# A change to a kernel

A Trainium2 kernel in raw Bass. Each change is traced through the code before it is run; then its result is given, and at the end why.

## The inputs

From the reference program:

~~~python
D_MODEL = 1024
BATCH = 1
SEQ = 1024
DEPTH = 1
CHUNK = 64
HEAD_DIM = 64
A_Q_HEADS = 8
A_KV_HEADS = 2
A_GROUP = A_Q_HEADS // A_KV_HEADS
A_WINDOW = 128
A_BAND = A_WINDOW // CHUNK
B_HEADS = 8
B_LEFT_CHUNKS = 8
B_BAND = B_LEFT_CHUNKS + 1
B_REL_CLIP = 256
T5_BUCKETS = 32
T5_MAX_DIST = 128
D_FF = 4 * D_MODEL
EPS = 1e-6
SCALE = HEAD_DIM ** -0.5
NEG = -1e30
A_Q_W = A_Q_HEADS * HEAD_DIM
A_KV_W = A_KV_HEADS * HEAD_DIM
B_W = B_HEADS * HEAD_DIM
MIX_W = A_Q_W + B_W
IN_W = A_Q_W + 2 * A_KV_W + 3 * B_W
kernel_name = "hybrid_swa_sink_chunked_relbias_block"
_drawn_inputs = setup_inputs
def setup_inputs(seed: int = 0) -> dict:
    key = jax.random.key(seed)
    ks = jax.random.split(key, 14)
    f32 = jnp.float32
    nrm = lambda k, shp, sc: jax.random.normal(k, shp, f32) * sc
    return {
        "x": nrm(ks[0], (BATCH, SEQ, D_MODEL), 1.0),
        "w_in": nrm(ks[1], (DEPTH, D_MODEL, IN_W), D_MODEL ** -0.5),
        "b_in": nrm(ks[2], (DEPTH, IN_W), 0.02),
        "w_out": nrm(ks[3], (DEPTH, MIX_W, D_MODEL), MIX_W ** -0.5),
        "sinks": nrm(ks[4], (DEPTH, A_Q_HEADS), 0.5),
        "t5_bias": nrm(ks[5], (T5_BUCKETS, A_Q_HEADS), 0.2),
        "rel_table": nrm(ks[6], (DEPTH, 2 * B_REL_CLIP + 1, B_HEADS), 0.2),
        "g_pre_mix": 1.0 + nrm(ks[7], (DEPTH, D_MODEL), 0.05),
        "g_post_mix": 1.0 + nrm(ks[8], (DEPTH, D_MODEL), 0.05),
        "g_pre_mlp": 1.0 + nrm(ks[9], (DEPTH, D_MODEL), 0.05),
        "g_post_mlp": 1.0 + nrm(ks[10], (DEPTH, D_MODEL), 0.05),
        "w_up": nrm(ks[11], (DEPTH, D_MODEL, D_FF), D_MODEL ** -0.5),
        "w_down": nrm(ks[12], (DEPTH, D_FF, D_MODEL), D_FF ** -0.5),
    }
def setup_inputs(seed=0):
    import zlib
    import numpy as np
    out = dict(_drawn_inputs(seed))
    spreads = {}
    factors = {'sinks': 8.0}
    for name, (base, spread) in spreads.items():
        noise = np.random.default_rng([zlib.crc32(name.encode()), seed]).standard_normal(out[name].shape)
        drawn = base * np.exp(spread * noise) if base else spread * noise
        out[name] = __import__('jax').numpy.asarray(drawn.astype(out[name].dtype))
    for name, factor in factors.items():
        out[name] = (out[name] * factor).astype(out[name].dtype)
    return out
~~~

## The kernel

This version passes the check below. Parts that the changes do not touch are left out, as marked.

~~~python
import math
from contextlib import ExitStack
import numpy as np
import concourse.bass as bass
from concourse import mybir
P = 128
D = 1024
SEQ = 1024
T = SEQ // P
KT = D // P
HD = 64
FF = 4 * D
CHUNK = 64
EPS = 1e-6
SCALE = HD ** -0.5
NEG = -1e30
NPROJ = 18
AK, AV, BV, BQ, BK = 4, 5, 6, 10, 14
FC = 256
NCH = FF // FC
A_KEYS, B_KEYS = 2, 5
LA, LB = 384, 768
UNITS = 2 * T
F32 = mybir.dt.float32
F32R = mybir.dt.float32r
ALU = mybir.AluOpType
ACT = mybir.ActivationFunctionType
def t5_runs():
    rel = np.arange(LA) - 255
    n = np.abs(rel)
    large = 8 + (np.log(np.maximum(n, 1).astype(np.float32) / np.float32(8)) / np.float32(math.log(16))
                 * np.float32(8)).astype(np.int32)
    b = np.where(rel > 0, 16, 0) + np.where(n < 8, n, np.minimum(large, 15))
    cuts = [0] + [j for j in range(1, LA) if b[j] != b[j - 1]] + [LA]
    return [(cuts[r], cuts[r + 1], int(b[cuts[r]])) for r in range(len(cuts) - 1)]
def build(nc, x, w_in, b_in, w_out, sinks, t5, rel, g_pre_mix, g_post_mix, g_pre_mlp, g_post_mlp,
          w_up, w_down, out):
    ctx = ExitStack()
    base = -(-nc.sbuf_base // 64) * 64
    def sb(name, kb, shape, dt=F32):
        return nc.alloc_sbuf_tensor_at(name, shape, dt, offset=base + int(kb * 1024))
    def sem(name):
        return ctx.enter_context(nc.semaphore(name))
    with ctx:
# ... lines 45 to 50 left out
        h1_lo = sb("h1_lo", 128, [P, KT, SEQ], F32R)
        relrow = sb("relrow", 172, [8, 520])
        brow = sb("brow", 175, [8, LB])
        t5row = sb("t5row", 178, [8, 32])
        arow = sb("arow", 179, [8, LA])
        wo_hi = sb("wo_hi", 0, [P, KT, D], F32R)
        wo_lo = sb("wo_lo", 32, [P, KT, D], F32R)
        qst = sb("qst", 96, [P, 2, 2, SEQ])
        vst = sb("vst", 112, [P, 2, T, P])
        bias = sb("bias", 120, [P, 2, 2, B_KEYS * P])
        prob_a = sb("prob_a", 130, [P, 4, A_KEYS * P])
        prob_b = sb("prob_b", 130, [P, 3, B_KEYS * P])
        probT = sb("probT", 137.5, [P, 4, B_KEYS * P])
        v_tok = sb("v_tok", 147.5, [P, 5, T, P])
        mix = sb("mix", 168, [P, KT, SEQ])
        wo_raw = sb("wo_raw", 200, [P, D])
        h2_hi = sb("h2_hi", 64, [P, KT, SEQ], F32R)
        h2_lo = sb("h2_lo", 96, [P, KT, SEQ], F32R)
        xr = sb("xr", 128, [P, 2, D])
        hs = sb("hs", 136, [P, 2, D])
# ... lines 71 to 88 left out
        ident = sb("ident", 206.5, [P, P])
        small = sb("small", 207, [P, 160])
        bcol = small[:, 0:18]
        g1 = small[:, 18:26]
        g2 = small[:, 26:34]
        sink = small[:, 34:42]
        ss1, std1, var1, ya1, rs1 = (small[:, 42 + 8 * n:50 + 8 * n] for n in range(5))
        nmax = small[:, 82:84]
        rsum = small[:, 86:88]
        esink = small[:, 88:90]
        rinv = small[:, 90:92]
        ss2, std2, var2, ya2, rs2 = (small[:, 92 + 4 * n:96 + 4 * n] for n in range(5))
        den = small[:, 112:114]
        epsc = small[:, 114:115]
        scol = small[:, 116:134]
        pairsink = small[:, 134:138]
        spare = small[:, 138:141]
        ps = ctx.enter_context(nc.psum_tensor("ps", [P, 8, 512], F32))
        def two(b):
            return ps[:, b:b + 2, :].rearrange("p b n -> p (b n)")
        def score_bank(n, group_a):
            return ps[:, n % 4, :] if group_a else two(2 * (n % 2))
        def prob_of(n, group_a):
            return prob_a[:, n % 4] if group_a else prob_b[:, n % 3]
        def blocks(ap):
            return ap.rearrange("p (k n) -> p k n", n=P)
        bdram = nc.dram_tensor("bias_rows", (8, LA + LB), F32).ap()
        a_rep = nc.dram_tensor("bias_a_rep", (8, P, LA), F32).ap()
        b_rep = nc.dram_tensor("bias_b_rep", (8, P, LB), F32).ap()
        x1_dram = nc.dram_tensor("x1_rows", (SEQ, D), F32).ap()
# ... lines 119 to 145 left out
        s_vd = sem("v_stored_by_dve")
        s_stage = [sem(f"pair_staged{n}") for n in range(2)]
        s_zero = sem("query_zeros_ready")
        s_vst = [sem(f"pair_values_staged{n}") for n in range(2)]
        s_bl = [sem(f"bias_landed{n}") for n in range(2)]
        s_bm = sem("bias_masked")
        s_qk = sem("scores_ready")
        s_nm = sem("negmax_ready")
        s_exp = sem("exp_ready")
        s_es = sem("sink_exp_ready")
        s_den = sem("denominator_ready")
        s_ri = sem("rowsum_inverted")
        s_p = sem("probs_ready")
        s_pt = sem("probs_transposed")
        s_pta = sem("probsT_by_act")
        s_ptd = sem("probsT_by_dve")
        s_pv = sem("pv_done")
        s_mix = sem("mix_stored")
        s_wo = sem("wo_landed")
        s_wohi = sem("wo_hi_ready")
# ... lines 166 to 203 left out
        def rstd(dve, chain, done, ss, std, var, ya, rs):
            nc.vector.tensor_scalar(var, ss, 1.0 / D, EPS, ALU.mult, ALU.add).then_inc(chain, 1)
            nc.vector.reciprocal(ya, std).then_inc(chain, 1)
            dve.wait_ge(chain, done + 2)
            nc.vector.tensor_tensor(rs, ya, ya, ALU.mult).then_inc(chain, 1)
            dve.wait_ge(chain, done + 3)
            nc.vector.tensor_tensor(rs, rs, var, ALU.mult).then_inc(chain, 1)
            dve.wait_ge(chain, done + 4)
            nc.vector.tensor_scalar(rs, rs, -0.5, 1.5, ALU.mult, ALU.add).then_inc(chain, 1)
            dve.wait_ge(chain, done + 5)
            nc.vector.tensor_tensor(rs, rs, ya, ALU.mult).then_inc(chain, 1)
        STEP = 6
        block = ctx.enter_context(nc.Block())
        @block.sync
        def _(sp):
            def load_x(g):
                for t in (2 * g, 2 * g + 1):
                    sp.dma_start(x_all[:, t], x[t * P:(t + 1) * P, :]).then_inc(s_x[t], 16)
# ... lines 222 to 246 left out
            def stage_scores(p):
                s = p % 2
                for hh in range(2):
                    rows = 64 * (p // 2) if p < 4 else 64 * hh
                    sp.dma_start(qst[rows:rows + 64, s, hh],
                                 qkv[64 * hh:64 * hh + 64, p if p < 4 else BQ + p - 4]).then_inc(s_stage[s], 16)
                for hh in range(2):
                    h = 2 * (p % 4) + hh
                    rep, length, keys = (a_rep, LA, A_KEYS * P) if p < 4 else (b_rep, LB, B_KEYS * P)
                    sp.dma_start(bias[:, s, hh, 0:keys],
                                 bass.AP(rep.tensor, h * P * length + P - 1, [[length - 1, P], [1, keys]])
                                 ).then_inc(s_bl[s], 16)
            def stage_values(p):
                s, kv = p % 2, p // 2
                if p < 4:
                    for hh in range(2):
                        sp.dma_start(vst[:, s, :, 64 * hh:64 * hh + 64],
                                     v_tok[:, 0, :, 64 * kv:64 * kv + 64]).then_inc(s_vst[s], 16)
                else:
                    sp.dma_start(vst[:, s], v_tok[:, 1 + p - 4]).then_inc(s_vst[s], 16)
            sp.wait_ge(s_rep, 32)
# ... lines 268 to 276 left out
            for p in range(8):
                if p >= 4:
                    for n in range(2 * (p - 4) + 1, 2 * (p - 4) + 3):
                        sp.wait_ge(s_wolo, n)
                        if n < KT:
                            sp.dma_start(wo_raw[:], w_out[n * P:n * P + P, :]).then_inc(s_wo, 16)
                        else:
                            sp.dma_start(up_raw[:], w_up[0]).then_inc(s_up, 16)
                            sp.dma_start(gy[:], bass.AP(g_post_mix.tensor, 0, [[0, P], [1, D]])).then_inc(s_gy, 16)
# ... lines 286 to 303 left out
            def load_up(c):
                sp.wait_ge(s_uphi, c)
                sp.wait_ge(s_uplo, c)
                sp.dma_start(up_raw[:], w_up[bass.ds(c, 1)].rearrange("a p k n -> (a p) k n")).then_inc(s_up, 16)
            def load_dn(c):
                sp.wait_ge(s_dnhi, c)
                sp.wait_ge(s_dnlo, c)
                sp.dma_start(dn_raw[:], w_down[bass.ds(c, 1)].rearrange("a p k n -> (a p) k n")
                             ).then_inc(s_dn, 16)
# ... lines 313 to 332 left out
            sp.wait_ge(s_out, 16 * T)
        @block.gpsimd
        def _(pool):
            nc.gpsimd.memset(ident[:], 0.0).then_inc(s_id, 1)
            pool.wait_ge(s_id, 1)
            nc.gpsimd.affine_select(out=ident[:], in_=ident[:], compare_op=ALU.not_equal, fill=1.0, base=0,
                                    pattern=[[-1, P]], channel_multiplier=1).then_inc(s_id, 1)
            pool.wait_ge(s_tab, 32)
            for lo, hi, b in t5_runs():
                last = nc.gpsimd.tensor_scalar(arow[:, lo:hi], t5row[:, b:b + 1].to_broadcast([8, hi - lo]),
                                               -1.0, None, ALU.mult)
            last.then_inc(s_rows, 1)
            nc.gpsimd.tensor_scalar(brow[:, 0:384], relrow[:, 0:1].to_broadcast([8, 384]), -1.0, None,
                                    ALU.mult)
            nc.gpsimd.tensor_scalar(brow[:, 384:LB], relrow[:, 1:385], -1.0, None, ALU.mult
                                    ).then_inc(s_rows, 1)
            pool.wait_ge(s_proj, NPROJ)
            for p in range(8):
                s = p % 2
                if p >= 2:
                    pool.wait_ge(s_pv, UNITS * (p - 1))
                if p < 4:
                    rows = 64 - 64 * (p // 2)
                    nc.gpsimd.memset(qst[rows:rows + 64, s], 0.0).then_inc(s_zero, 1)
                else:
                    nc.gpsimd.memset(qst[64:128, s, 0], 0.0).then_inc(s_zero, 1)
                pool.wait_ge(s_bl[s], 32 * (p // 2 + 1))
                if p < 4:
                    nc.gpsimd.memset(bias[0:64, s, :, 0:64], -NEG)
                    nc.gpsimd.memset(bias[0:64, s, :, 192:256], -NEG)
                    nc.gpsimd.memset(bias[64:128, s, :, 0:128], -NEG).then_inc(s_bm, 1)
                else:
                    nc.gpsimd.memset(bias[0:64, s, :, 576:640], -NEG)
                    nc.gpsimd.memset(bias[64:128, s, :, 0:64], -NEG).then_inc(s_bm, 1)
            for t in range(T):
                s = t % 2
                pool.wait_ge(s_of, t + 1)
                pool.wait_ge(s_xf[s], 16 * (t // 2 + 1))
                nc.gpsimd.tensor_tensor(y[:, t], y[:, t], xf[:, s], ALU.add).then_inc(s_o, 1)
        @block.scalar
        def _(act):
            act.wait_ge(s_ch1, 1)
            nc.scalar.activation(spare[:, 2:3], epsc, ACT.Sqrt).then_inc(s_warm, 1)
            def sums_of_squares(g):
                for t in (2 * g, 2 * g + 1):
                    act.wait_ge(s_x[t], 16)
                    if t:
                        act.wait_ge(s_ss1, t)
                    nc.scalar.activation(two(6), x_all[:, t], ACT.Square, accum_out=ss1[:, t:t + 1]
                                         ).then_inc(s_ss1, 1)
                act.wait_ge(s_ss1, 2 * g + 2)
                nc.scalar.activation(std1[:, 2 * g:2 * g + 2], ss1[:, 2 * g:2 * g + 2], ACT.Sqrt, bias=epsc,
                                     scale=1.0 / D).then_inc(s_std1, 1)
            def h1_hi_tiles(g):
                for t in (2 * g, 2 * g + 1):
                    act.wait_ge(s_t1, t + 1)
                    nc.scalar.activation(h1_hi[:, :, t * P:(t + 1) * P], blocks(two(2 * (t % 2))), ACT.Copy
                                         ).then_inc(s_h1hi, 1)
            def win_hi_tile(s, landed):
                act.wait_ge(s_win[s], landed)
                for k in range(KT):
                    last = nc.scalar.activation(win_hi[:, s, k], win_raw[:, s, k], ACT.Copy, scale=g1[:, k:k + 1])
                last.then_inc(s_winhi, 1)
            sums_of_squares(0)
# ... lines 397 to 407 left out
            with act.Fori(0, NPROJ // 2 - 1) as i:
                for s in range(2):
                    act.wait_ge(s_proj, 2 * i + s + 1)
                    nc.scalar.activation(qkv[:, 2 * i + s, :], two(4 + 2 * s), ACT.Identity,
                                         bias=bcol[:, bass.ds(2 * i + s, 1)],
                                         scale=scol[:, bass.ds(2 * i + s, 1)]).then_inc(s_pev, 1)
                    win_hi_tile(s, 16 * i + 32)
            for j in range(NPROJ - 2, NPROJ):
                act.wait_ge(s_proj, j + 1)
                nc.scalar.activation(qkv[:, j, :], two(4 + 2 * (j % 2)), ACT.Identity,
                                     bias=bcol[:, j:j + 1], scale=scol[:, j:j + 1]).then_inc(s_pev, 1)
            for v in range(5):
                act.wait_ge(s_vt, 2 * v + 1)
                nc.scalar.activation(v_tok[:, v, 0:4, :].rearrange("p t d -> p (t d)"), ps[:, 2 * (v % 2), :],
                                     ACT.Copy).then_inc(s_va, 1)
            def attention(base, group_a, first_pair):
                w = A_KEYS if group_a else B_KEYS
                def exp(n):
                    t, hh = (n % UNITS) // 2, n % 2
                    c0 = (w - min(t + 1, w)) * P
                    act.wait_ge(s_nm, base + n + 1)
                    nc.scalar.activation(prob_of(n, group_a)[:, c0:w * P], prob_of(n, group_a)[:, c0:w * P], ACT.Exp,
                                         bias=nmax[:, hh:hh + 1], scale=-1.0,
                                         accum_out=rsum[:, hh:hh + 1]).then_inc(s_exp, 1)
                    if group_a:
                        nc.scalar.activation(esink[:, hh:hh + 1], pairsink[:, 2 * (n // UNITS) + hh:
                                                                           2 * (n // UNITS) + hh + 1],
                                             ACT.Exp, bias=nmax[:, hh:hh + 1], scale=-1.0).then_inc(s_es, 1)
                def store_mix(n):
                    t, hh, pair = (n % UNITS) // 2, n % 2, n // UNITS
                    if hh == 1 and t % 4 == 3:
                        g = t // 4
                        act.wait_ge(s_pv, base + n + 1)
                        nc.scalar.activation(
                            mix[:, first_pair + pair + (0 if group_a else 4), g * 512:g * 512 + 512],
                            ps[:, 6 + g, :], ACT.Copy).then_inc(s_mix, 1)
                exp(0)
                for n in range(2 * UNITS):
                    t, hh, pair = (n % UNITS) // 2, n % 2, n // UNITS
                    nk = min(t + 1, w)
                    if n + 1 < 2 * UNITS:
                        exp(n + 1)
                    act.wait_ge(s_pt, base + n + 1)
                    half = nk // 2 * P
                    nc.scalar.activation(probT[:, n % 4, half:nk * P], ps[:, 5, 0:nk * P - half], ACT.Copy
                                         ).then_inc(s_pta, 1)
                    if n >= 3:
                        store_mix(n - 3)
                    if not group_a and hh == 0:
                        kt, q = 2 * (first_pair + pair) + t // 4, t % 4
                        cols = slice(q * 256, q * 256 + 256)
                        if q == 0:
                            act.wait_ge(s_wo, 16 * (kt + 1))
                        nc.scalar.activation(wo_hi[:, kt, cols], wo_raw[:, cols], ACT.Copy).then_inc(s_wohi, 1)
                store_mix(2 * UNITS - 1)
            with act.Fori(0, 2) as i:
                attention(2 * UNITS * i, True, 2 * i)
            with act.Fori(0, 2) as i:
                attention(4 * UNITS + 2 * UNITS * i, False, 2 * i)
            def mix_hi(t, s):
                nc.scalar.activation(mixr_hi[:, s], mix[:, :, bass.ts(t, P)], ACT.Copy).then_inc(s_mh, 1)
            def h2_hi_tile(t):
                act.wait_ge(s_t2, t + 1)
                nc.scalar.activation(h2_hi[:, :, bass.ts(t, P)], blocks(two(4)), ACT.Copy).then_inc(s_h2hi, 1)
            def out_norm(t, s, between, before_h):
                act.wait_ge(s_y, t + 1)
                nc.scalar.activation(two(6), two(2 * s), ACT.Square, accum_out=ss2[:, s:s + 1]).then_inc(s_ssq, 1)
                act.wait_ge(s_ssq, 2 * t + 1)
                nc.scalar.activation(std2[:, s:s + 1], ss2[:, s:s + 1], ACT.Sqrt, bias=epsc, scale=1.0 / D
                                     ).then_inc(s_std2, 1)
                between()
                act.wait_ge(s_x1, t + 1)
                nc.scalar.activation(two(6), xr[:, s], ACT.Square, accum_out=ss2[:, 2 + s:3 + s]).then_inc(s_ssq, 1)
                act.wait_ge(s_ssq, 2 * t + 2)
                nc.scalar.activation(std2[:, 2 + s:3 + s], ss2[:, 2 + s:3 + s], ACT.Sqrt, bias=epsc, scale=1.0 / D
                                     ).then_inc(s_std2, 1)
                before_h()
                act.wait_ge(s_ch2, STEP * (2 * t + 2))
                nc.scalar.activation(hs[:, s], xr[:, s], ACT.Copy, scale=rs2[:, 2 + s:3 + s]).then_inc(s_h, 1)
            def nothing():
                pass
            def up_hi_chunk(c, dst=up_hi):
                act.wait_ge(s_up, 16 * (c + 1))
                for k in range(KT):
                    last = nc.scalar.activation(dst[:, k], up_raw[:, k], ACT.Copy, scale=g2[:, k:k + 1])
                last.then_inc(s_uphi, 1)
            act.wait_ge(s_mix, 16)
# ... lines 495 to 502 left out
                    def other_tiles():
                        mix_hi(t + 2, s)
                        h2_hi_tile(t - 2)
                    out_norm(t, s, other_tiles, nothing)
            def last_tiles():
                h2_hi_tile(T - 4)
                act.wait_ge(s_wofree, 1)
                up_hi_chunk(0)
# ... lines 511 to 513 left out
            def dn_hi_chunk(c):
                act.wait_ge(s_dn, 16 * (c + 1))
                nc.scalar.activation(dn_hi[:], dn_raw[:], ACT.Copy).then_inc(s_dnhi, 1)
            def u_hi_banks(c, slot, banks=range(4)):
                for b in banks:
                    blk, ft = b // 2, b % 2
                    act.wait_ge(s_ub, 4 * c + b + 1)
                    nc.scalar.activation(relu[:, b % 2], ps[:, b, :], ACT.Relu).then_inc(s_relu, 1)
                    act.wait_ge(s_usq, 4 * c + b + 1)
                    nc.scalar.activation(u_hi[slot][:, ft, blk * 512:blk * 512 + 512], usq[:, b % 2], ACT.Copy
                                         ).then_inc(s_uhi, 1)
# ... lines 525 to 529 left out
            def mlp_step(c, slot, last_up):
                if not isinstance(c, int) or c > 0:
                    act.wait_ge(s_d, T * c)
                dn_hi_chunk(c)
                if slot is not None:
                    u_hi_banks(c + 1, slot)
                if not last_up:
                    act.wait_ge(s_ub, 4 * (c + 2))
                    up_hi_chunk(c + 2)
# ... lines 539 to 545 left out
            for t in range(T):
# ... lines 547 to 549 left out
                act.wait_ge(s_ssf, t + 1)
                nc.scalar.activation(std1[:, t:t + 1], ss1[:, t:t + 1], ACT.Sqrt, bias=epsc, scale=1.0 / D
                                     ).then_inc(s_stdf, 1)
        @block.vector
        def _(dve):
# ... lines 555 to 559 left out
            def win_lo_tile(s, ready):
                dve.wait_ge(s_winhi, ready)
                for k in range(KT):
                    last = nc.vector.scalar_tensor_tensor(
                        out=win_lo[:, s, k], in0=win_raw[:, s, k], scalar=g1[:, k:k + 1],
                        in1=win_hi[:, s, k].bitcast(F32), op0=ALU.mult, op1=ALU.subtract)
                last.then_inc(s_winlo, 1)
            def normalize_x(g):
                two_cols = slice(2 * g, 2 * g + 2)
                dve.wait_ge(s_std1, g + 1)
                rstd(dve, s_ch1, 1 + STEP * g, ss1[:, two_cols], std1[:, two_cols], var1[:, two_cols],
                     ya1[:, two_cols], rs1[:, two_cols])
                dve.wait_ge(s_ch1, 1 + STEP * (g + 1))
                for t in (2 * g, 2 * g + 1):
                    nc.vector.tensor_scalar(x_all[:, t], x_all[:, t], rs1[:, t:t + 1], None, ALU.mult
                                            ).then_inc(s_xn, 1)
            def h1_lo_tiles(g):
                for t in (2 * g, 2 * g + 1):
                    dve.wait_ge(s_h1hi, t + 1)
                    cols = slice(t * P, (t + 1) * P)
                    nc.vector.tensor_tensor(h1_lo[:, :, cols], blocks(two(2 * (t % 2))),
                                            h1_hi[:, :, cols].bitcast(F32), ALU.subtract).then_inc(s_h1lo, 1)
# ... lines 582 to 598 left out
            for v in range(5):
                dve.wait_ge(s_vt, 2 * v + 2)
                nc.vector.tensor_copy(v_tok[:, v, 4:8, :].rearrange("p t d -> p (t d)"), ps[:, 2 * (v % 2) + 1, :]
                                      ).then_inc(s_vd, 1)
            def attention(base, group_a, first_pair):
                w = A_KEYS if group_a else B_KEYS
                def scores(n):
                    t, hh, pair = (n % UNITS) // 2, n % 2, n // UNITS
                    c0, c1 = (w - min(t + 1, w)) * P, w * P
                    if n % UNITS == 0:
                        dve.wait_ge(s_bm, first_pair + pair + (1 if group_a else 5))
                    slots = 4 if group_a else 3
                    if n >= slots:
                        dve.wait_ge(s_pt, base + n - slots + 1)
                    dve.wait_ge(s_qk, base + n + 1)
                    nc.vector.memset(spare[:, n % 2:n % 2 + 1], 0.0)
                    nc.vector.tensor_tensor_reduce(
                        prob_of(n, group_a)[:, c0:c1], score_bank(n, group_a)[:, 0:c1 - c0], bias[:, pair, hh, c0:c1], 1.0,
                        pairsink[:, 2 * pair + hh:2 * pair + hh + 1] if group_a else 3.0e38, ALU.add, ALU.min,
                        nmax[:, hh:hh + 1]).then_inc(s_nm, 1)
                def denominator(n):
                    hh = n % 2
                    dve.wait_ge(s_exp, base + n + 1)
                    if group_a:
                        dve.wait_ge(s_es, base + n + 1)
                        nc.vector.tensor_tensor(den[:, hh:hh + 1], rsum[:, hh:hh + 1], esink[:, hh:hh + 1],
                                                ALU.add).then_inc(s_den, 1)
                    else:
                        nc.vector.reciprocal(rinv[:, hh:hh + 1], rsum[:, hh:hh + 1]).then_inc(s_ri, 1)
                def normalize(n):
                    hh = n % 2
                    c0, c1 = (w - min((n % UNITS) // 2 + 1, w)) * P, w * P
                    if group_a:
                        dve.wait_ge(s_den, base + n + 1)
                        nc.vector.reciprocal(rinv[:, hh:hh + 1], den[:, hh:hh + 1]).then_inc(s_ri, 1)
                    dve.wait_ge(s_ri, base + n + 1)
                    nc.vector.tensor_scalar(prob_of(n, group_a)[:, c0:c1], prob_of(n, group_a)[:, c0:c1], rinv[:, hh:hh + 1],
                                            None, ALU.mult).then_inc(s_p, 1)
                def copy_transposed(n):
                    nk = min((n % UNITS) // 2 + 1, w)
                    half = nk // 2 * P
                    if nk > 1:
                        dve.wait_ge(s_pt, base + n + 1)
                        nc.vector.tensor_copy(probT[:, n % 4, 0:half], ps[:, 4, 0:half]).then_inc(s_ptd, 1)
                if group_a:
                    nc.vector.tensor_copy(pairsink[:], sink[:, bass.ds(2 * first_pair, 4)]).then_inc(s_psink, 1)
                    dve.wait_ge(s_psink, base_body[0] + 1)
                    nc.vector.memset(spare[:, 2:3], 0.0)
                scores(0)
                scores(1)
                denominator(0)
                normalize(0)
                for n in range(2 * UNITS):
                    t, hh, pair = (n % UNITS) // 2, n % 2, n // UNITS
                    if n + 2 < 2 * UNITS:
                        scores(n + 2)
                    if n + 1 < 2 * UNITS:
                        denominator(n + 1)
                    copy_transposed(n)
                    if n + 1 < 2 * UNITS:
                        normalize(n + 1)
                    if not group_a and hh == 0:
                        kt, q = 2 * (first_pair + pair) + t // 4, t % 4
                        cols = slice(q * 256, q * 256 + 256)
                        dve.wait_ge(s_wohi, 4 * kt + q + 1)
                        last = nc.vector.tensor_tensor(wo_lo[:, kt, cols], wo_raw[:, cols],
                                                       wo_hi[:, kt, cols].bitcast(F32), ALU.subtract)
                        if q == 3:
# ... lines 667 to 669 left out
            with dve.Fori(0, 2) as i:
                base_body[0] = i
                attention(2 * UNITS * i, True, 2 * i)
            with dve.Fori(0, 2) as i:
                attention(4 * UNITS + 2 * UNITS * i, False, 2 * i)
            def mix_lo(t, s):
                dve.wait_ge(s_mh, t + 1)
                nc.vector.tensor_tensor(mixr_lo[:, s], mix[:, :, bass.ts(t, P)], mixr_hi[:, s].bitcast(F32),
                                        ALU.subtract).then_inc(s_ml, 1)
            def h2_lo_tile(t):
                dve.wait_ge(s_h2hi, t + 1)
                cols = bass.ts(t, P)
                nc.vector.tensor_tensor(h2_lo[:, :, cols], blocks(two(4)), h2_hi[:, :, cols].bitcast(F32),
                                        ALU.subtract).then_inc(s_h2lo, 1)
            def out_norm(t, s, landed, between, before_rstd):
# ... lines 685 to 687 left out
                dve.wait_ge(s_ch2, 2 * STEP * t + STEP)
                if not isinstance(t, int) or t >= 2:
                    dve.wait_ge(s_t2, t - 1)
                nc.vector.scalar_tensor_tensor(out=hs[:, s], in0=two(2 * s), scalar=rs2[:, one], in1=gy[:],
# ... lines 692 to 694 left out
                dve.wait_ge(s_xr[s], landed)
                nc.vector.tensor_tensor(xr[:, s], xr[:, s], hs[:, s], ALU.add).then_inc(s_x1, 1)
                before_rstd()
                dve.wait_ge(s_std2, 2 * t + 2)
                rstd(dve, s_ch2, 2 * STEP * t + STEP, ss2[:, two_], std2[:, two_], var2[:, two_], ya2[:, two_],
                     rs2[:, two_])
            def nothing():
                pass
            def up_lo_k(k, c=0, hi=up_hi, lo=up_lo):
                if k == 0:
                    dve.wait_ge(s_uphi, c + 1)
                last = nc.vector.scalar_tensor_tensor(
                    out=lo[:, k], in0=up_raw[:, k], scalar=g2[:, k:k + 1], in1=hi[:, k].bitcast(F32),
                    op0=ALU.mult, op1=ALU.subtract)
                if k == KT - 1:
                    last.then_inc(s_uplo, 1)
            def dn_lo_chunk(c):
                dve.wait_ge(s_dnhi, c + 1)
                nc.vector.tensor_tensor(dn_lo[:], dn_raw[:], dn_hi[:].bitcast(F32), ALU.subtract
                                        ).then_inc(s_dnlo, 1)
# ... lines 715 to 723 left out
            def last_tiles():
                h2_lo_tile(T - 4)
                for k in range(KT):
                    up_lo_k(k)
# ... lines 728 to 730 left out
            h2_lo_tile(T - 1)
            def u_banks(c, slot, banks=range(4), first=False):
                for b in banks:
                    blk, ft, r = b // 2, b % 2, b % 2
                    cols = slice(blk * 512, blk * 512 + 512)
                    dve.wait_ge(s_relu, 4 * c + b + 1)
                    nc.vector.tensor_tensor(usq[:, r], relu[:, r], relu[:, r], ALU.mult).then_inc(s_usq, 1)
                    dve.wait_ge(s_uhi, 4 * c + b + 1)
                    nc.vector.tensor_tensor(u_lo[slot][:, ft, cols], usq[:, r], u_hi[slot][:, ft, cols].bitcast(F32),
                                            ALU.subtract).then_inc(s_ulo, 1)
            def y_tiles(c, first, prefetch):
                for t in range(T):
                    dve.wait_ge(s_d, T * c + t + 1)
                    src = two(4 + 2 * (t % 2))
                    if first:
                        nc.vector.tensor_copy(y[:, t], src).then_inc(s_yadd, 1)
                    else:
                        nc.vector.tensor_tensor(y[:, t], src, y[:, t], ALU.add).then_inc(s_yadd, 1)
                    if prefetch and 2 <= t < 2 + KT // 2:
                        up_lo_k(2 * t - 4, c + 2)
                        up_lo_k(2 * t - 3, c + 2)
# ... lines 752 to 772 left out
            def finish(t):
                one = slice(t, t + 1)
                dve.wait_ge(s_stdf, t + 1)
                rstd(dve, s_chf, STEP * t, ss1[:, one], std1[:, one], var1[:, one], ya1[:, one], rs1[:, one])
                dve.wait_ge(s_chf, STEP * t + STEP)
                nc.vector.scalar_tensor_tensor(out=y[:, t], in0=y[:, t], scalar=rs1[:, one], in1=gf[:],
                                               op0=ALU.mult, op1=ALU.mult).then_inc(s_of, 1)
            for t in range(T):
                dve.wait_ge(s_d, T * (NCH - 1) + t + 1)
                nc.vector.tensor_tensor(y[:, t], two(4 + 2 * (t % 2)), y[:, t], ALU.add).then_inc(s_yadd, 1)
                if t >= 1:
                    finish(t - 1)
            finish(T - 1)
        @block.tensor
        def _(pe):
            def three(out, w_hi_, w_lo_, x_hi_, x_lo_, start, stop):
                pe.matmul(out, w_hi_, x_hi_, start=start, stop=False)
                pe.matmul(out, w_hi_, x_lo_, start=False, stop=False)
                return pe.matmul(out, w_lo_, x_hi_, start=False, stop=stop)
            def x_transposes(g):
                for t in (2 * g, 2 * g + 1):
                    pe.wait_ge(s_xn, t + 1)
                    if t >= 2:
                        pe.wait_ge(s_h1hi, t - 1)
                        pe.wait_ge(s_h1lo, t - 1)
                    for k in range(KT):
                        last = pe.transpose(ps[:, 2 * (t % 2) + k // 4, (k % 4) * P:(k % 4) * P + P],
                                            x_all[:, t, k * P:(k + 1) * P], ident[:])
                    last.then_inc(s_t1, 1)
            def project(s, blk, ks=range(KT)):
                cols = slice(blk * 512, blk * 512 + 512)
                for k in ks:
                    last = three(ps[:, 4 + 2 * s + blk, :], win_hi[:, s, k], win_lo[:, s, k],
                                 h1_hi[:, k, cols], h1_lo[:, k, cols], k == 0, k == KT - 1)
                return last
# ... lines 808 to 833 left out
            for v in range(5):
                for half in range(2):
                    if v >= 2:
                        pe.wait_ge((s_va, s_vd)[half], v - 1)
                    for q in range(4):
                        t = 4 * half + q
                        last = pe.transpose(ps[:, 2 * (v % 2) + half, q * P:(q + 1) * P], qkv[:, AV + v, t * P:(t + 1) * P],
                                            ident[:])
                    last.then_inc(s_vt, 1)
            pe.wait_ge(s_va, 5)
            pe.wait_ge(s_vd, 5)
            def attention(base, copies, group_a, first_pair, landed, values_landed):
                w = A_KEYS if group_a else B_KEYS
                ahead = 4 if group_a else 2
                def scores(n):
                    t, hh, pair = (n % UNITS) // 2, n % 2, n // UNITS
                    nk = min(t + 1, w)
                    if n % UNITS == 0:
                        pe.wait_ge(s_stage[pair], landed)
                        pe.wait_ge(s_zero, first_pair + pair + (1 if group_a else 5))
                    if n >= ahead:
                        pe.wait_ge(s_nm, base + n - ahead + 1)
                    first = (t + 1 - nk) * P
                    for c in range(0, nk * P, 512):
                        c1 = min(c + 512, nk * P)
                        keys = slice(first + c, first + c1)
                        last = pe.matmul(score_bank(n, group_a)[:, c:c1], qst[:, pair, hh, t * P:(t + 1) * P],
                                         qkv[:, AK, keys] if group_a else
                                         qkv[:, bass.ds(BK + first_pair + pair, 1), keys].rearrange("p a n -> p (a n)"),
                                         start=True, stop=True)
                    last.then_inc(s_qk, 1)
                def transposes(n):
                    nk = min((n % UNITS) // 2 + 1, w)
                    c0 = (w - nk) * P
                    pe.wait_ge(s_p, base + n + 1)
                    for k in range(nk):
                        bank, at = (4, k) if k < nk // 2 else (5, k - nk // 2)
                        last = pe.transpose(ps[:, bank, at * P:(at + 1) * P],
                                            prob_of(n, group_a)[:, c0 + k * P:c0 + (k + 1) * P], ident[:])
                    last.then_inc(s_pt, 1)
                def weigh(m):
                    t, pair = m % T, m // T
                    nk = min(t + 1, w)
                    if t == 0:
                        pe.wait_ge(s_vst[pair], values_landed)
                    for k in range(nk):
                        key = t + 1 - nk + k
                        for hh in range(2):
                            last = pe.matmul(ps[64 * hh:64 * hh + 64, 6 + t // 4, (t % 4) * P:(t % 4) * P + P],
                                             vst[:, pair, key, 64 * hh:64 * hh + 64],
                                             probT[:, (2 * m + hh) % 4, k * P:(k + 1) * P],
                                             start=(k == 0), stop=(k == nk - 1))
                    last.then_inc(s_pv, 2)
                def copied(n):
                    pe.wait_ge(s_pta, base + n + 1)
                    if (n % UNITS) // 2 > 0:
                        pe.wait_ge(s_ptd, copies + n - 2 * (n // UNITS + 1) + 1)
                for n in range(3):
                    scores(n)
                for m in range(UNITS):
                    if m < UNITS - 1:
                        scores(2 * m + 3)
                    if m >= 1:
                        copied(2 * m - 1)
                    transposes(2 * m)
                    if m < UNITS - 2:
                        scores(2 * m + 4)
                    copied(2 * m)
                    transposes(2 * m + 1)
                    if m >= 1:
                        weigh(m - 1)
                copied(2 * UNITS - 1)
                weigh(UNITS - 1)
            per_body = 2 * UNITS - 4
            with pe.Fori(0, 2) as i:
                attention(2 * UNITS * i, per_body * i, True, 2 * i, 32 * i + 32, 32 * i + 32)
            with pe.Fori(0, 2) as i:
                attention(4 * UNITS + 2 * UNITS * i, 2 * per_body + per_body * i, False, 2 * i,
                          64 + 32 * i + 32, 64 + 16 * i + 16)
            def out_tile(t, s, low_first=False):
                pe.wait_ge(s_mh, t + 1)
                pe.wait_ge(s_ml, t + 1)
                if low_first:
                    for blk in range(2):
                        for k in range(KT):
                            last = pe.matmul(ps[:, 2 * s + blk, :], mixr_hi[:, s, k],
                                             wo_lo[:, k, blk * 512:blk * 512 + 512], start=(k == 0), stop=False)
                    last.then_inc(s_wofree, 1)
                    for blk in range(2):
                        for k in range(KT):
                            cols = slice(blk * 512, blk * 512 + 512)
                            pe.matmul(ps[:, 2 * s + blk, :], mixr_hi[:, s, k], wo_hi[:, k, cols],
                                      start=False, stop=False)
                            last = pe.matmul(ps[:, 2 * s + blk, :], mixr_lo[:, s, k], wo_hi[:, k, cols],
                                             start=False, stop=(k == KT - 1))
                else:
                    for blk in range(2):
                        cols = slice(blk * 512, blk * 512 + 512)
                        for k in range(KT):
                            last = three(ps[:, 2 * s + blk, :], mixr_hi[:, s, k], mixr_lo[:, s, k],
                                         wo_hi[:, k, cols], wo_lo[:, k, cols], k == 0, k == KT - 1)
                last.then_inc(s_y, 1)
            def h_transposes(t, s):
                pe.wait_ge(s_h, t + 1)
                if not isinstance(t, int) or t > 0:
                    pe.wait_ge(s_h2hi, t)
                    pe.wait_ge(s_h2lo, t)
                for k in range(KT):
                    last = pe.transpose(two(4)[:, k * P:(k + 1) * P], hs[:, s, k * P:(k + 1) * P], ident[:])
                last.then_inc(s_t2, 1)
# ... lines 944 to 956 left out
            h_transposes(T - 4, 0)
            out_tile(T - 1, 1, low_first=True)
            h_transposes(T - 3, 1)
            def up_bank(c, b, hi, lo):
                blk, ft = b // 2, b % 2
                cols = slice(blk * 512, blk * 512 + 512)
                fc = slice(ft * P, ft * P + P)
                for k in range(KT):
                    last = three(ps[:, b, :], hi[:, k, fc], lo[:, k, fc],
                                 h2_hi[:, k, cols], h2_lo[:, k, cols], k == 0, k == KT - 1)
                last.then_inc(s_ub, 1)
            def up(c, hi=up_hi, lo=up_lo):
                pe.wait_ge(s_uphi, c + 1)
                pe.wait_ge(s_uplo, c + 1)
                for b in range(4):
                    pe.wait_ge(s_relu, 4 * (c - 1) + b + 1)
                    up_bank(c, b, hi, lo)
            def down(c, slot):
                pe.wait_ge(s_dnhi, c + 1)
                pe.wait_ge(s_dnlo, c + 1)
                for t in range(T):
                    if t >= 2:
                        pe.wait_ge(s_yadd, T * c + t - 1)
                    if t % (T // 2) == 0:
                        pe.wait_ge(s_uhi, 4 * c + (2 if t == 0 else 4))
                        pe.wait_ge(s_ulo, 4 * c + (2 if t == 0 else 4))
                    for blk in range(2):
                        cols = slice(blk * 512, blk * 512 + 512)
# ... lines 985 to 1012 left out
def kernel(x, w_in, b_in, w_out, sinks, t5_bias, rel_table, g_pre_mix, g_post_mix, g_pre_mlp, g_post_mlp,
# ... lines 1014 to 1019 left out
    def tiles(w, rows, cols):
        k, n = w.shape
        return w.reshape(k // rows, rows, n // cols, cols).transpose(2, 1, 0, 3)
# ... lines 1023 to 1040 left out
    for name, v in arrays.items():
        v = _np.ascontiguousarray(v)
        feed[f"in_{name}"] = v
        args[name] = nc.dram_tensor(f"in_{name}", v.shape, _mybir.dt.from_np(v.dtype), kind="ExternalInput").ap()
    out = nc.dram_tensor("out_x", (SEQ, D), _mybir.dt.from_np(_np.dtype("float32")), kind="ExternalOutput").ap()
# ... lines 1046 to 1049 left out
~~~

## The check

Each version is built for the chip and then run in the instruction-level simulator with its race detector on. The run must end, and the outputs must be finite and agree with the reference within bounds. A version can fail by a data race, a semaphore race, a deadlock, NaN or inf, wrong values, a read of memory that it has not written, or a refusal by the build. The simulator fills memory that was never written with NaN and refuses most reads of bytes that still belong to an earlier tile.

## Change 1, to the kernel above

~~~diff
--- before.py
+++ after.py
@@ -57,8 +57,10 @@
         wo_lo = sb("wo_lo", 32, [P, KT, D], F32R)
         qst = sb("qst", 96, [P, 2, 2, SEQ])
         vst = sb("vst", 112, [P, 2, T, P])
-        bias = sb("bias", 120, [P, 2, 2, B_KEYS * P])
-        prob_a = sb("prob_a", 130, [P, 4, A_KEYS * P])
+        bias_a = sb("bias_a", 120, [P, 2, 2, A_KEYS * P])
+        bias_b = sb("bias_b", 120, [P, 2, 2, B_KEYS * P])
+        score_a = sb("score_a", 124, [P, 4, A_KEYS * P + 1])
+        prob_a = sb("prob_a", 130, [P, 4, A_KEYS * P + 1])
         prob_b = sb("prob_b", 130, [P, 3, B_KEYS * P])
         probT = sb("probT", 137.5, [P, 4, B_KEYS * P])
         v_tok = sb("v_tok", 147.5, [P, 5, T, P])
@@ -95,10 +97,8 @@
         ss1, std1, var1, ya1, rs1 = (small[:, 42 + 8 * n:50 + 8 * n] for n in range(5))
         nmax = small[:, 82:84]
         rsum = small[:, 86:88]
-        esink = small[:, 88:90]
         rinv = small[:, 90:92]
         ss2, std2, var2, ya2, rs2 = (small[:, 92 + 4 * n:96 + 4 * n] for n in range(5))
-        den = small[:, 112:114]
         epsc = small[:, 114:115]
         scol = small[:, 116:134]
         pairsink = small[:, 134:138]
@@ -152,8 +152,6 @@
         s_qk = sem("scores_ready")
         s_nm = sem("negmax_ready")
         s_exp = sem("exp_ready")
-        s_es = sem("sink_exp_ready")
-        s_den = sem("denominator_ready")
         s_ri = sem("rowsum_inverted")
         s_p = sem("probs_ready")
         s_pt = sem("probs_transposed")
@@ -253,7 +251,7 @@
                 for hh in range(2):
                     h = 2 * (p % 4) + hh
                     rep, length, keys = (a_rep, LA, A_KEYS * P) if p < 4 else (b_rep, LB, B_KEYS * P)
-                    sp.dma_start(bias[:, s, hh, 0:keys],
+                    sp.dma_start((bias_a if p < 4 else bias_b)[:, s, hh],
                                  bass.AP(rep.tensor, h * P * length + P - 1, [[length - 1, P], [1, keys]])
                                  ).then_inc(s_bl[s], 16)
             def stage_values(p):
@@ -358,12 +356,12 @@
                     nc.gpsimd.memset(qst[64:128, s, 0], 0.0).then_inc(s_zero, 1)
                 pool.wait_ge(s_bl[s], 32 * (p // 2 + 1))
                 if p < 4:
-                    nc.gpsimd.memset(bias[0:64, s, :, 0:64], -NEG)
-                    nc.gpsimd.memset(bias[0:64, s, :, 192:256], -NEG)
-                    nc.gpsimd.memset(bias[64:128, s, :, 0:128], -NEG).then_inc(s_bm, 1)
+                    nc.gpsimd.memset(bias_a[0:64, s, :, 0:64], -NEG)
+                    nc.gpsimd.memset(bias_a[0:64, s, :, 192:256], -NEG)
+                    nc.gpsimd.memset(bias_a[64:128, s, :, 0:128], -NEG).then_inc(s_bm, 1)
                 else:
-                    nc.gpsimd.memset(bias[0:64, s, :, 576:640], -NEG)
-                    nc.gpsimd.memset(bias[64:128, s, :, 0:64], -NEG).then_inc(s_bm, 1)
+                    nc.gpsimd.memset(bias_b[0:64, s, :, 576:640], -NEG)
+                    nc.gpsimd.memset(bias_b[64:128, s, :, 0:64], -NEG).then_inc(s_bm, 1)
             for t in range(T):
                 s = t % 2
                 pool.wait_ge(s_of, t + 1)
@@ -426,13 +424,12 @@
                     t, hh = (n % UNITS) // 2, n % 2
                     c0 = (w - min(t + 1, w)) * P
                     act.wait_ge(s_nm, base + n + 1)
-                    nc.scalar.activation(prob_of(n, group_a)[:, c0:w * P], prob_of(n, group_a)[:, c0:w * P], ACT.Exp,
-                                         bias=nmax[:, hh:hh + 1], scale=-1.0,
+                    if group_a:
+                        src, dst = score_a[:, n % 4, c0:], prob_a[:, n % 4, c0:]
+                    else:
+                        src = dst = prob_b[:, n % 3, c0:]
+                    nc.scalar.activation(dst, src, ACT.Exp, bias=nmax[:, hh:hh + 1], scale=-1.0,
                                          accum_out=rsum[:, hh:hh + 1]).then_inc(s_exp, 1)
-                    if group_a:
-                        nc.scalar.activation(esink[:, hh:hh + 1], pairsink[:, 2 * (n // UNITS) + hh:
-                                                                           2 * (n // UNITS) + hh + 1],
-                                             ACT.Exp, bias=nmax[:, hh:hh + 1], scale=-1.0).then_inc(s_es, 1)
                 def store_mix(n):
                     t, hh, pair = (n % UNITS) // 2, n % 2, n // UNITS
                     if hh == 1 and t % 4 == 3:
@@ -448,9 +445,13 @@
                     if n + 1 < 2 * UNITS:
                         exp(n + 1)
                     act.wait_ge(s_pt, base + n + 1)
-                    half = nk // 2 * P
-                    nc.scalar.activation(probT[:, n % 4, half:nk * P], ps[:, 5, 0:nk * P - half], ACT.Copy
-                                         ).then_inc(s_pta, 1)
+                    if group_a:
+                        nc.scalar.activation(probT[:, n % 4, 0:nk * P], ps[:, 4 + n % 2, 0:nk * P], ACT.Copy
+                                             ).then_inc(s_pta, 1)
+                    else:
+                        half = nk // 2 * P
+                        nc.scalar.activation(probT[:, n % 4, half:nk * P], ps[:, 5, 0:nk * P - half], ACT.Copy
+                                             ).then_inc(s_pta, 1)
                     if n >= 3:
                         store_mix(n - 3)
                     if not group_a and hh == 0:
@@ -607,30 +608,24 @@
                     c0, c1 = (w - min(t + 1, w)) * P, w * P
                     if n % UNITS == 0:
                         dve.wait_ge(s_bm, first_pair + pair + (1 if group_a else 5))
-                    slots = 4 if group_a else 3
-                    if n >= slots:
-                        dve.wait_ge(s_pt, base + n - slots + 1)
+                    if group_a and n % UNITS < 4:
+                        nc.vector.tensor_copy(score_a[:, n % 4, w * P:], pairsink[:, 2 * pair + hh:2 * pair + hh + 1])
+                    if not group_a and n >= 3:
+                        dve.wait_ge(s_pt, base + n - 2)
                     dve.wait_ge(s_qk, base + n + 1)
                     nc.vector.memset(spare[:, n % 2:n % 2 + 1], 0.0)
                     nc.vector.tensor_tensor_reduce(
-                        prob_of(n, group_a)[:, c0:c1], score_bank(n, group_a)[:, 0:c1 - c0], bias[:, pair, hh, c0:c1], 1.0,
+                        (score_a[:, n % 4] if group_a else prob_b[:, n % 3])[:, c0:c1],
+                        score_bank(n, group_a)[:, 0:c1 - c0], (bias_a if group_a else bias_b)[:, pair, hh, c0:c1], 1.0,
                         pairsink[:, 2 * pair + hh:2 * pair + hh + 1] if group_a else 3.0e38, ALU.add, ALU.min,
                         nmax[:, hh:hh + 1]).then_inc(s_nm, 1)
-                def denominator(n):
+                def invert(n):
                     hh = n % 2
                     dve.wait_ge(s_exp, base + n + 1)
-                    if group_a:
-                        dve.wait_ge(s_es, base + n + 1)
-                        nc.vector.tensor_tensor(den[:, hh:hh + 1], rsum[:, hh:hh + 1], esink[:, hh:hh + 1],
-                                                ALU.add).then_inc(s_den, 1)
-                    else:
-                        nc.vector.reciprocal(rinv[:, hh:hh + 1], rsum[:, hh:hh + 1]).then_inc(s_ri, 1)
+                    nc.vector.reciprocal(rinv[:, hh:hh + 1], rsum[:, hh:hh + 1]).then_inc(s_ri, 1)
                 def normalize(n):
                     hh = n % 2
                     c0, c1 = (w - min((n % UNITS) // 2 + 1, w)) * P, w * P
-                    if group_a:
-                        dve.wait_ge(s_den, base + n + 1)
-                        nc.vector.reciprocal(rinv[:, hh:hh + 1], den[:, hh:hh + 1]).then_inc(s_ri, 1)
                     dve.wait_ge(s_ri, base + n + 1)
                     nc.vector.tensor_scalar(prob_of(n, group_a)[:, c0:c1], prob_of(n, group_a)[:, c0:c1], rinv[:, hh:hh + 1],
                                             None, ALU.mult).then_inc(s_p, 1)
@@ -646,15 +641,16 @@
                     nc.vector.memset(spare[:, 2:3], 0.0)
                 scores(0)
                 scores(1)
-                denominator(0)
+                invert(0)
                 normalize(0)
                 for n in range(2 * UNITS):
                     t, hh, pair = (n % UNITS) // 2, n % 2, n // UNITS
                     if n + 2 < 2 * UNITS:
                         scores(n + 2)
                     if n + 1 < 2 * UNITS:
-                        denominator(n + 1)
-                    copy_transposed(n)
+                        invert(n + 1)
+                    if not group_a:
+                        copy_transposed(n)
                     if n + 1 < 2 * UNITS:
                         normalize(n + 1)
                     if not group_a and hh == 0:
@@ -867,7 +863,10 @@
                     c0 = (w - nk) * P
                     pe.wait_ge(s_p, base + n + 1)
                     for k in range(nk):
-                        bank, at = (4, k) if k < nk // 2 else (5, k - nk // 2)
+                        if group_a:
+                            bank, at = 4 + n % 2, k
+                        else:
+                            bank, at = (4, k) if k < nk // 2 else (5, k - nk // 2)
                         last = pe.transpose(ps[:, bank, at * P:(at + 1) * P],
                                             prob_of(n, group_a)[:, c0 + k * P:c0 + (k + 1) * P], ident[:])
                     last.then_inc(s_pt, 1)
@@ -886,7 +885,7 @@
                     last.then_inc(s_pv, 2)
                 def copied(n):
                     pe.wait_ge(s_pta, base + n + 1)
-                    if (n % UNITS) // 2 > 0:
+                    if not group_a and (n % UNITS) // 2 > 0:
                         pe.wait_ge(s_ptd, copies + n - 2 * (n // UNITS + 1) + 1)
                 for n in range(3):
                     scores(n)
@@ -894,11 +893,14 @@
                     if m < UNITS - 1:
                         scores(2 * m + 3)
                     if m >= 1:
-                        copied(2 * m - 1)
+                        copied(2 * m - (2 if group_a else 1))
                     transposes(2 * m)
                     if m < UNITS - 2:
                         scores(2 * m + 4)
-                    copied(2 * m)
+                    if not group_a:
+                        copied(2 * m)
+                    elif m >= 1:
+                        copied(2 * m - 1)
                     transposes(2 * m + 1)
                     if m >= 1:
                         weigh(m - 1)
@@ -906,9 +908,9 @@
                 weigh(UNITS - 1)
             per_body = 2 * UNITS - 4
             with pe.Fori(0, 2) as i:
-                attention(2 * UNITS * i, per_body * i, True, 2 * i, 32 * i + 32, 32 * i + 32)
+                attention(2 * UNITS * i, 0, True, 2 * i, 32 * i + 32, 32 * i + 32)
             with pe.Fori(0, 2) as i:
-                attention(4 * UNITS + 2 * UNITS * i, 2 * per_body + per_body * i, False, 2 * i,
+                attention(4 * UNITS + 2 * UNITS * i, per_body * i, False, 2 * i,
                           64 + 32 * i + 32, 64 + 16 * i + 16)
             def out_tile(t, s, low_first=False):
                 pe.wait_ge(s_mh, t + 1)
~~~

### Trace

1. The hunks in order.
 - Buffers: `bias` splits into `bias_a` and `bias_b`, both at 120; `score_a` is new at 124; `prob_a` slots grow to 257 columns.
 - `esink`, `den`, `s_es` and `s_den` go.
 - SP `stage_scores` writes `bias_a` or `bias_b`; the Pool memsets follow the same names.
 - ACT `exp`: group A reads `score_a`, writes `prob_a`, with the sink as an extra column; the `esink` activation goes.
 - ACT copies columns `0:nk * P` of bank `4 + n % 2` to `probT` for group A.
 - DVE `scores`: sink copy into column 256, output to `score_a`, and the group A `s_pt` wait is gone. `denominator` becomes `invert`; `copy_transposed` is group B only.
 - PE: group A transposes go to bank `4 + n % 2`, the `copied` calls shift, and the `s_ptd` bases change.

2. Addresses, per partition, relative to `base`. `bias_a` is 2·2·256·4 = 4096 bytes, 120 to 124 KiB: slot 0 is 120–122, slot 1 is 122–124. `bias_b` is 2·2·640·4 = 10240 bytes, 120 to 130: slot 0 is 120–125, slot 1 is 125–130. `score_a` is 4·257·4 = 4112 bytes, 124 to 128.016, slot 0 being 124–125.004. `prob_a` is 130 to 134.016, inside the span of `prob_b` (130–137.5). The old `bias` had one stride, so pair parity 0 always used 120–125 and parity 1 used 125–130. Now slot 0 of `bias_b` covers both slots of `bias_a` and nearly all of `score_a` slot 0. This overlay is tested in step 8.

3. Is the sink column written before `exp` reads it, with the right value? `scores(n)` for n%16 in 0..3 does `tensor_copy(score_a[:, n % 4, w * P:], pairsink[...])`, a [P,1] to [P,1] SBUF copy, legal on VectorE. Slot parity equals n parity, so a slot keeps one `hh`; n = 4..15 reuse it. The tensor_tensor_reduce writes only columns c0..255. `exp` reads c0..256; at t=0 that is 128..256, all written. The old term was exp(nmax − pairsink), and column 256 with scale −1 gives the same value, summed into `rsum`. `pairsink` is ready by the `s_psink` wait. The `s_nm` increment sits on a later instruction of the same strict-FIFO queue.

4. Can DVE overwrite a `score_a` slot that `exp(n-4)` still reads? `scores(n)` runs in iteration n−2; iteration n−3 ran `invert(n-2)`, whose `dve.wait_ge(s_exp, base + n + 1)` with that argument needs n−1 exps. Thus exp(n−4) has finished. For n=16, the pair change, the same wait gives 15 exps. At the second body, `invert(31)` has passed. The same waits protect `nmax[hh]`, last read by exp(n−2).

5. Can `exp(n)` overwrite a `prob_a` slot before its transpose? `exp(n+1)` in ACT iteration n follows iteration n−1's wait `s_pt >= base + n`, so transposes(n−1) are done; the slot's old user is n−3. Normalize writes it after `s_ri`, itself behind `s_exp`. The dropped DVE `s_pt` wait for group A is replaced by this.

6. PE banks. At m=0, transposes 0 and 1 use banks 4 and 5. At m=1, `copied(0)` precedes transposes(2), and `copied(1)` precedes transposes(3) and weigh(0). At m=15, `copied(28)` precedes transposes(30), `copied(29)` precedes transposes(31), and the tail runs `copied(31)`. So each bank is read out before rewriting, and ACT on one bank faces PE on the other. `probT` slot 2m%4 was last read by weigh(m−2), which precedes transposes(2m) on PE, whose matmuls complete in order per the Trainium skill's TensorE page. Group A now increments no `s_ptd`, and the group B base became `per_body * i`: 0, then 28. Both agree.

7. Group A to B on `prob_b`: DVE's last `s_pt` wait in group A is gone, while B's scores(0) writes 130–132.5 over `prob_a` slots. Is transposes(31) finished? `dve.wait_ge(s_qk, base + n + 1)` needs 65, incremented by a PE matmul issued after transposes(31) and weigh(15). In-order completion closes this.

8. Now the overlay across the A/B boundary. UNITS is 16 and each weigh adds 2 to `s_pv`, so a pair adds 16. Pair 3 is the second pair of the second group A body: DVE uses `bias_a[:, 1, hh, c0:c1]`, at 122–124, for its sixteen units, and ACT reads `score_a` slot 0, at 124–125.004, for units 0, 4, 8 and 12 of the pair. SP's `stage_scores(4)` has s=0 and writes `bias_b[:, 0, 0]` at 120–122.5 and `bias_b[:, 0, 1]` at 122.5–125. Must it wait for pair 3?

9. The SP wait around the calls lies in the left-out lines 268–276 or 286–303, which the diff does not alter. The printed evidence: Pool at p=4 waits `s_pv >= 16*3 = 48`, the end of pair 2, before clearing the other qst rows, and staging alternates slots with p % 2, the two-pair lookahead for which `qst`, `vst` and the old `bias` were laid out. With that release, the p=4 DMA may start when pair 3 starts. Nothing DVE or ACT does in pair 3 holds it; pair 3 ends only at `s_pv` 64. The old code was safe, since pair 3 read 125–130 and p=4 wrote 120–125.

10. Follow it to the bytes. `bias_b` row 0, columns 512..639 of hh=0 are 122–122.5, the first 128 columns of `bias_a[:, 1, 0]`. DVE reads these for hh=0 units with t ≥ 1 in pair 3. The hh=1 row covers the rest of `bias_a[:, 1]` and `score_a[:, 0]` up to 125. Pool then memsets `bias_b[64:128, 0, :, 0:64]`, at 122.5–122.75 for hh=1, inside `bias_a[:, 1, 0]` columns 128..191, after only `s_pv` 48 and the DMA's own `s_bl`. The printed waits have no edge from pair 3's reads to these writes. Only a hidden SP wait for 64 would order them, through `s_bl`.

11. Remaining place: p=5 writes 125–130, over `score_a` slots 1 to 3. Under the same rule its wait is `s_pv >= 64`, after all group A exps, so that half closes. The first `score_a` write follows `s_bm`, hence `s_proj` 18, so `h1_lo` at 128 is finished with.

12. Weighing: the sink column, bank exchange and semaphore bases hold. The overlay of `bias_b` slot 0 on `bias_a` slot 1 and `score_a` slot 0 does not, with the p=4 staging released at the end of pair 2. The unseen SP line is the one reservation. The forecast is a data race, reported between the p=4 bias DMA and pair 3's DVE or ACT accesses; wrong values would be its consequence.

Verdict before the run: it fails with a data race (chance of passing: 9 in 100).

### Result

The version failed with a data race.

~~~text
RaceCondition: Single-core race (core 0)
WRITE(bias_b_65) without proper synchronization with prior op READ(bias_a_64) which is DVE instruction #475, but this WRITE is only synchronized with DVE instructions through #467. The current op is SDMA packets on HWDGE queue of SP (qSPDynamicHW) engines 0,1,2,3,4,5,6,7,8,9,10,11,12,13,14,15 (#63 on engine 0).
Prior Instruction I-1975 : DVE TENSOR_TENSOR_REDUCE_ADD_MIN out=[dt.float32@score_a_66_set:[[1028, 128], [1, 256]], dt.float32@small_98_set+82:[[160, 128], [1, 1]]] in=[dt.float32@ps_set:[[4096, 128], [1, 256]], dt.float32@bias_a_64_set+512:[[1024, 128], [1, 256]], dt.float32@small_98_set+136:[[160, 128], [1, 1]], 1] isa_opcode=174 verify=True op_name=TENSOR_TENSOR_REDUCE_ADD_MIN rd1_en=True subdim=0 shape=CustomDveShape.TTSS imm2=0.0 row=1 perf_max=0 stateful=False 
Current Instruction I-188 :  SP DMACopy out=[dt.float32@bias_b_65_set:[[2560, 128], [1, 640]]] in=[dt.float32@bias_b_rep_set+127:[[767, 128], [1, 640]]] queue=qSPDynamicHW mode=Copy oob_is_err=True cce_op=AluOpType.bypass single_packet=False ant_dge_precooked=True  update:S[bias_landed0]+=16
~~~

## Trying a fix

Steps 8 to 10 found this fault: SP's `bias_b_65` slot 0 write races the DVE #475 read of `bias_a_64_set+512`, slot 1, with waits covering DVE only through #467. A repair must separate the slot parities; layout alone does, trusting no left-out wait.

~~~diff
--- before.py
+++ after.py
@@ -58,8 +58,8 @@
         qst = sb("qst", 96, [P, 2, 2, SEQ])
         vst = sb("vst", 112, [P, 2, T, P])
-        bias_a = sb("bias_a", 120, [P, 2, 2, A_KEYS * P])
+        bias_a = sb("bias_a", 120, [P, 2, 5, A_KEYS * P])[:, :, 0:2]
         bias_b = sb("bias_b", 120, [P, 2, 2, B_KEYS * P])
-        score_a = sb("score_a", 124, [P, 4, A_KEYS * P + 1])
-        prob_a = sb("prob_a", 130, [P, 4, A_KEYS * P + 1])
+        score_a = sb("score_a", 127, [P, 4, A_KEYS * P + 1])
+        prob_a = sb("prob_a", 131.5, [P, 4, A_KEYS * P + 1])
         prob_b = sb("prob_b", 130, [P, 3, B_KEYS * P])
         probT = sb("probT", 137.5, [P, 4, B_KEYS * P])
~~~

The slot stride becomes 5 KiB, so `bias_a` uses 120–122 and 125–127. `score_a` ends at 131.016, `prob_a` runs from 131.5 to 135.516, below `probT`. The p=4 DMA then meets only pair 2's bias. `prob_b` now covers `score_a` too, but its first write follows `s_qk` 65, behind transposes(31). The p=5 DMA covers `score_a` and likely waits for `s_pv` 64. That hidden wait and the sliced view are the remaining risks. Chance of passing: 87 in 100.

The patched version passed the check.

The run confirms that separating the slots by pair parity cures the fault, with no wait added; the patched version was not run on a chip. No part of the change is given up. "trusting no left-out wait" is false: the p=4 and p=5 DMAs into `bias_a` and `score_a` bytes still rest on SP's left-out waits, as the forecast says for p=5, a guess at left-out lines. "A repair must separate the slot parities" is too strict: a wait before the p=4 bias DMA that covers pair 3's reads would order them as well. The three moves were not tested alone.

## Why change 1 failed

The rule that decides the case is the race detector's: a write must be ordered after every earlier read of its bytes. Before the change one slot stride served both groups, so parity kept pair 3's reads away from the p=4 write. A chip would be harmed too: the Trainium skill's overview calls unsynchronised access to the same memory a real hazard, and the DMA can replace bias words before DVE reads them (not run).

The trace in hindsight. The forecast was right. Step 10 decided it, finding the 122–122.5 overlap between p=4's hh=0 write and pair 3's bias reads. Step 9 rested on the left-out SP wait, flagged as such; the result settles that it does not cover all of pair 3.

Step 10, "no edge from pair 3's reads to these writes": false for the earliest under the trace's `s_pv` 48. That count comes from weigh(7), issued after transposes(17), which waits for normalize(17); DVE runs scores(18) before that. Reads n=16 to 18 are therefore ordered, and those from n=19 on are not. Step 10's "Only a hidden SP wait for 64 would order them" is too strict: `s_pv` 62 comes from weigh(14), issued after transposes(31), which waits for normalize(31), after all of pair 3's bias reads and exps. Step 9's "may start when pair 3 starts" is too early under the same count, and its "Nothing DVE or ACT does in pair 3 holds it" is false: normalize(17), DVE work of pair 3, does.

Step 11, "over `score_a` slots 1 to 3": 125–130 also holds slot 0's sink column, at 125 KiB; its closing wait covers that. Step 7, "B's scores(0) writes 130–132.5", gives the whole slot: that unit has t = 0 and writes columns 512..639, at 132–132.5, and the wait named there still covers them.

To carry over. When a double-buffered SBUF tensor is split into two overlaid tensors with different slot strides, compute each slot's byte range and check that staging the next phase's slot overlaps only bytes whose last reader its wait covers.
